# A change to a kernel

A Trainium2 kernel in Tile. Each change is traced through the code before it is run; then its result is given, and at the end why.

## The reference

~~~python
import jax, jax.numpy as jnp
from jax import lax
import numpy as np
D_MODEL = 2048
BATCH = 1
SEQ = 256
DEPTH = 1
N_HEADS = 16
HEAD_DIM = 128
D_LIN = N_HEADS * HEAD_DIM
CONV_QKV = 4
CHUNK = 64
POOL_WINDOWS = (2, 4, 8, 16)
N_POOL_GROUPS = len(POOL_WINDOWS)
D_POOL = D_MODEL
POOL_GROUP_DIM = D_POOL // N_POOL_GROUPS
D_FF = 5632
CONV_FFN = 3
EPS = 1e-6
D_IN_PROJ = 4 * D_LIN + 2 * N_HEADS + D_POOL + 2 * D_MODEL
kernel_name = "hybrid_gdn_pool_convglu_trunk"
def rmsnorm(x, w):
    xf = x.astype(jnp.float32)
    y = xf * lax.rsqrt(jnp.mean(xf * xf, axis=-1, keepdims=True) + EPS)
    return (y * w.astype(jnp.float32)).astype(x.dtype)
def l2norm(x):
    xf = x.astype(jnp.float32)
    return xf * lax.rsqrt(jnp.sum(xf * xf, axis=-1, keepdims=True) + EPS)
def causal_dwconv(x, w):
    width = w.shape[0]
    seq = x.shape[1]
    xp = jnp.pad(x, ((0, 0), (width - 1, 0), (0, 0)))
    y = xp[:, 0:seq] * w[0]
    for j in range(1, width):
        y = y + xp[:, j:j + seq] * w[j]
    return y
def gated_delta_rule(q, k, v, g, beta):
    f32 = jnp.float32
    q, k, v, g, beta = (t.astype(f32) for t in (q, k, v, g, beta))
    bsz, seq, nh, dk = q.shape
    dv = v.shape[-1]
    pad = (-seq) % CHUNK
    if pad:
        q, k, v = (jnp.pad(t, ((0, 0), (0, pad), (0, 0), (0, 0))) for t in (q, k, v))
        g, beta = (jnp.pad(t, ((0, 0), (0, pad), (0, 0))) for t in (g, beta))
    n_chunks = (seq + pad) // CHUNK
    def to_chunks(t):
        return t.reshape(bsz, n_chunks, CHUNK, nh, t.shape[-1]).transpose(0, 3, 1, 2, 4)
    q, k, v = to_chunks(q), to_chunks(k), to_chunks(v)
    g = g.reshape(bsz, n_chunks, CHUNK, nh).transpose(0, 3, 1, 2)
    beta = beta.reshape(bsz, n_chunks, CHUNK, nh).transpose(0, 3, 1, 2)
    g = jnp.cumsum(g, axis=-1)
    tril = jnp.tril(jnp.ones((CHUNK, CHUNK), dtype=bool))
    strict = jnp.tril(jnp.ones((CHUNK, CHUNK), dtype=bool), k=-1)
    diff = g[..., :, None] - g[..., None, :]
    decay = jnp.exp(jnp.where(tril, diff, -jnp.inf))
    k_beta = k * beta[..., None]
    v_beta = v * beta[..., None]
    lmat = jnp.where(strict, jnp.einsum('bhnid,bhnjd->bhnij', k_beta, k) * decay, 0.0)
    amat = lmat + jnp.eye(CHUNK, dtype=f32)
    rhs = jnp.concatenate([v_beta, k_beta * jnp.exp(g)[..., None]], axis=-1)
    sol = lax.linalg.triangular_solve(amat, rhs, left_side=True, lower=True, unit_diagonal=True)
    u_val = sol[..., :dv]
    w_cum = sol[..., dv:]
    attn_intra = jnp.einsum('bhnid,bhnjd->bhnij', q, k) * decay
    q_decay = q * jnp.exp(g)[..., None]
    k_to_end = k * jnp.exp(g[..., -1:] - g)[..., None]
    chunk_decay = jnp.exp(g[..., -1])
    xs = tuple(jnp.moveaxis(t, 2, 0) for t in (u_val, w_cum, q_decay, attn_intra, k_to_end, chunk_decay))
    def step(state, inp):
        u_c, w_c, qd_c, at_c, ke_c, dec_c = inp
        v_new = u_c - jnp.einsum('bhcd,bhdv->bhcv', w_c, state)
        o_c = jnp.einsum('bhcd,bhdv->bhcv', qd_c, state) + jnp.einsum('bhij,bhjv->bhiv', at_c, v_new)
        state = state * dec_c[..., None, None] + jnp.einsum('bhcd,bhcv->bhdv', ke_c, v_new)
        return state, o_c
    state0 = jnp.zeros((bsz, nh, dk, dv), dtype=f32)
    _, o = lax.scan(step, state0, xs)
    o = o.transpose(1, 0, 3, 2, 4).reshape(bsz, n_chunks * CHUNK, nh, dv)
    return o[:, :seq]
def causal_multiscale_pool(u):
    seq = u.shape[1]
    uf = u.astype(jnp.float32)
    cs = jnp.pad(jnp.cumsum(uf, axis=1), ((0, 0), (1, 0), (0, 0), (0, 0)))
    t = jnp.arange(seq)
    outs = []
    for gi, win in enumerate(POOL_WINDOWS):
        hi = cs[:, 1:, gi]
        lo = cs[:, jnp.maximum(t + 1 - win, 0), gi]
        cnt = jnp.minimum(t + 1, win).astype(jnp.float32)
        outs.append((hi - lo) / cnt[None, :, None])
    pooled = jnp.stack(outs, axis=2)
    return (pooled - uf).astype(u.dtype)
def setup_inputs(seed: int = 0) -> dict:
    key = jax.random.key(seed)
    ks = jax.random.split(key, 20)
    f32 = jnp.float32
    def nrm(k, shape, scale):
        return jax.random.normal(k, shape, f32) * scale
    def gain(k, shape):
        return 1.0 + 0.02 * jax.random.normal(k, shape, f32)
    x = jax.random.normal(ks[0], (BATCH, SEQ, D_MODEL), f32)
    a_init = jax.random.uniform(ks[4], (DEPTH, N_HEADS), f32, 1.0, 16.0)
    dt = jnp.exp(jax.random.uniform(ks[5], (DEPTH, N_HEADS), f32, np.log(1e-3), np.log(1e-1)))
    dt_bias = dt + jnp.log(-jnp.expm1(-dt))
    return {
        "x": x,
        "norm_mix_w": gain(ks[1], (DEPTH, D_MODEL)),
        "w_in": nrm(ks[2], (DEPTH, D_MODEL, D_IN_PROJ), D_MODEL ** -0.5),
        "conv_qkv_w": nrm(ks[3], (DEPTH, CONV_QKV, 3 * D_LIN), CONV_QKV ** -0.5),
        "a_log": jnp.log(a_init),
        "dt_bias": dt_bias,
        "gdn_norm_w": gain(ks[6], (DEPTH, HEAD_DIM)),
        "pool_w": nrm(ks[7], (DEPTH, N_POOL_GROUPS, POOL_GROUP_DIM, POOL_GROUP_DIM), POOL_GROUP_DIM ** -0.5),
        "pool_scale": gain(ks[8], (DEPTH, D_POOL)),
        "w_out": nrm(ks[9], (DEPTH, D_MODEL, D_MODEL), D_MODEL ** -0.5),
        "norm_ffn_w": gain(ks[10], (DEPTH, D_MODEL)),
        "w_up": nrm(ks[11], (DEPTH, D_MODEL, 2 * D_FF), D_MODEL ** -0.5),
        "conv_ffn_w": nrm(ks[12], (DEPTH, CONV_FFN, D_FF), CONV_FFN ** -0.5),
        "conv_ffn_b": nrm(ks[13], (DEPTH, D_FF), 0.02),
        "w_down": nrm(ks[14], (DEPTH, D_FF, D_MODEL), D_FF ** -0.5),
        "norm_final_w": gain(ks[15], (D_MODEL,)),
    }
def reference(x, norm_mix_w, w_in, conv_qkv_w, a_log, dt_bias, gdn_norm_w, pool_w, pool_scale,
              w_out, norm_ffn_w, w_up, conv_ffn_w, conv_ffn_b, w_down, norm_final_w):
    bsz, seq, _ = x.shape
    splits = np.cumsum([D_LIN, D_LIN, D_LIN, D_LIN, N_HEADS, N_HEADS, D_POOL, D_MODEL]).tolist()
    for l in range(DEPTH):
        h = rmsnorm(x, norm_mix_w[l])
        proj = jnp.einsum('bsd,de->bse', h, w_in[l])
        q, k, v, z, b_raw, a_raw, p_in, g_a, g_b = jnp.split(proj, splits, axis=-1)
        qkv = jax.nn.silu(causal_dwconv(jnp.concatenate([q, k, v], axis=-1), conv_qkv_w[l]))
        q, k, v = jnp.split(qkv, 3, axis=-1)
        q = l2norm(q.reshape(bsz, seq, N_HEADS, HEAD_DIM)) * (HEAD_DIM ** -0.5)
        k = l2norm(k.reshape(bsz, seq, N_HEADS, HEAD_DIM))
        v = v.reshape(bsz, seq, N_HEADS, HEAD_DIM)
        beta = jax.nn.sigmoid(b_raw.astype(jnp.float32))
        g_log = -jnp.exp(a_log[l].astype(jnp.float32)) * jax.nn.softplus(
            a_raw.astype(jnp.float32) + dt_bias[l].astype(jnp.float32))
        o = gated_delta_rule(q, k, v, g_log, beta).astype(x.dtype)
        o = rmsnorm(o, gdn_norm_w[l]) * jax.nn.silu(z.reshape(bsz, seq, N_HEADS, HEAD_DIM))
        y_a = o.reshape(bsz, seq, D_LIN)
        pooled = causal_multiscale_pool(p_in.reshape(bsz, seq, N_POOL_GROUPS, POOL_GROUP_DIM))
        y_b = jnp.einsum('bsgc,gcd->bsgd', pooled, pool_w[l]).reshape(bsz, seq, D_POOL) * pool_scale[l]
        mixed = jax.nn.sigmoid(g_a) * y_a + jax.nn.sigmoid(g_b) * y_b
        x = x + jnp.einsum('bsd,de->bse', mixed, w_out[l])
        h = rmsnorm(x, norm_ffn_w[l])
        gate, up = jnp.split(jnp.einsum('bsd,df->bsf', h, w_up[l]), 2, axis=-1)
        gate = causal_dwconv(gate, conv_ffn_w[l]) + conv_ffn_b[l]
        x = x + jnp.einsum('bsf,fd->bsd', jax.nn.gelu(gate, approximate=False) * up, w_down[l])
    return rmsnorm(x, norm_final_w)
_drawn_inputs = setup_inputs
def setup_inputs(seed=0):
    import zlib
    import numpy as np
    out = dict(_drawn_inputs(seed))
    spreads = {}
    factors = {'norm_mix_w': 3.73,
     'gdn_norm_w': 26.761,
     'pool_scale': 22.147,
     'norm_ffn_w': 15.191,
     'conv_ffn_b': 21.378,
     'norm_final_w': 7.545}
    for name, (base, spread) in spreads.items():
        noise = np.random.default_rng([zlib.crc32(name.encode()), seed]).standard_normal(out[name].shape)
        drawn = base * np.exp(spread * noise) if base else spread * noise
        out[name] = __import__('jax').numpy.asarray(drawn.astype(out[name].dtype))
    for name, factor in factors.items():
        out[name] = (out[name] * factor).astype(out[name].dtype)
    return out
~~~

## The kernel

This version passes the check below.

~~~python
from contextlib import ExitStack
import concourse.bass as bass
import concourse.tile as tile
from concourse import bass_utils, mybir
from concourse._compat import with_exitstack
F32 = mybir.dt.float32
F32R = mybir.dt.float32r
I32 = mybir.dt.int32
AF = mybir.ActivationFunctionType
ALU = mybir.AluOpType
P = 128
S = 256
D = 2048
NH = 16
KD = D // P
DFF = 5632
KF = DFF // P
EPS = 1e-6
WINDOWS = (2, 4, 8, 16)
PAD = 16
C_Q, C_K, C_V, C_Z = 0, 2048, 4096, 6144
C_B, C_P, C_GA, C_GB = 8192, 8224, 10272, 12320
B0 = 32
NR = P // B0
AHEAD = 2
WAIT = 5
@with_exitstack
def kernel_body(
    ctx: ExitStack,
    tc: tile.TileContext,
    x: bass.AP,
    norm_mix_w: bass.AP,
    w_in: bass.AP,
    conv_qkv_w: bass.AP,
    a_log: bass.AP,
    dt_bias: bass.AP,
    gdn_norm_w: bass.AP,
    pool_w: bass.AP,
    pool_scale: bass.AP,
    w_out: bass.AP,
    norm_ffn_w: bass.AP,
    w_up: bass.AP,
    conv_ffn_w: bass.AP,
    conv_ffn_b: bass.AP,
    w_down: bass.AP,
    norm_final_w: bass.AP,
    out: bass.AP,
):
    nc = tc.nc
    mm = nc.tensor.matmul
    cpool = ctx.enter_context(tc.tile_pool(name="cpool", bufs=1))
    big = ctx.enter_context(tc.tile_pool(name="big", bufs=1))
    wpool = ctx.enter_context(tc.tile_pool(name="wpool", bufs=3))
    dpool = ctx.enter_context(tc.tile_pool(name="dram", bufs=2, space=bass.MemoryType.DRAM))
    psm = ctx.enter_context(tc.tile_pool(name="psm", bufs=2, space=bass.MemoryType.PSUM))
    psg = ctx.enter_context(tc.tile_pool(name="psg", bufs=4, space=bass.MemoryType.PSUM))
    cnt = [0]
    def nm(s):
        cnt[0] += 1
        return f"{s}_{cnt[0]}"
    def pg(shape=(P, 512)):
        return psg.tile(list(shape), F32, tag="g", name=nm("psg"))
    def cols(w, base, nk):
        return [w[c * 256 : (c + 1) * 256, base : base + 512].rearrange("(k p) f -> p k f", p=P)
                for c in range(nk // 2)]
    srcs = []
    for g in range(4):
        for base in (C_K, C_Q, C_V, C_P, C_GB):
            srcs += cols(w_in[0], base + 512 * g, KD)
            if g == 0 and base == C_K:
                srcs += [w_in[0, c * 1024 : (c + 1) * 1024, C_B : C_B + P].rearrange("(k p) f -> p k f", p=P)
                         for c in range(2)]
        srcs += cols(pool_w[0, g], 0, 4)
        for base in (C_Z, C_GA):
            srcs += cols(w_in[0], base + 512 * g, KD)
    for c in range(4):
        srcs += cols(w_out[0], 512 * c, KD)
    for c in range(DFF // 512):
        srcs += cols(w_up[0], 512 * c, KD) + cols(w_up[0], DFF + 512 * c, KD)
    for c in range(4):
        srcs += cols(w_down[0], 512 * c, KF)
    made = []
    taken = [0]
    def weights():
        begin(taken[0] + AHEAD + 1)
        taken[0] += 1
        return made[taken[0] - 1]
    def begin(n):
        while len(made) < min(len(srcs), n):
            src = srcs[len(made)]
            shape = list(src.shape)
            raw = wpool.tile(shape, F32, tag="raw", name=nm("raw"), bufs=4)
            nc.sync.dma_start(raw, src)
            hi = wpool.tile(shape, F32R, tag="whi", name=nm("whi"))
            nc.scalar.copy(hi, raw)
            lo = wpool.tile(shape, F32R, tag="wlo", name=nm("wlo"))
            nc.vector.tensor_tensor(lo, raw, hi.bitcast(F32), op=ALU.subtract)
            made.append((hi, lo))
    side_work = [iter(())]
    def side():
        next(side_work[0], None)
    def drain():
        for _ in side_work[0]:
            pass
    def gemm_b(rh, rl, nk):
        ps = psm.tile([P, 4, S], F32, tag="m", name=nm("psm"))
        for c in range(nk // 2):
            hi, lo = weights()
            for kk in range(2):
                k = 2 * c + kk
                for f in range(4):
                    w = hi[:, kk, f * P : (f + 1) * P]
                    mm(ps[:, f, :], w, rh(k), start=(k == 0 and f % 2 == 0), stop=False,
                       skip_group_check=True)
                    mm(ps[:, f, :], w, rl(k), start=False, stop=False, skip_group_check=True)
                for f in range(4):
                    mm(ps[:, f, :], lo[:, kk, f * P : (f + 1) * P], rh(k), start=False,
                       stop=(k == nk - 1), skip_group_check=True)
                side()
        return ps
    def gemm_a(lh, ll, nk):
        ps = psm.tile([P, 2, 512], F32, tag="m", name=nm("psm"))
        for c in range(nk // 2):
            hi, lo = weights()
            for kk in range(2):
                k = 2 * c + kk
                for t in range(2):
                    mm(ps[:, t, :], lh(k, t), hi[:, kk, :], start=(k == 0), stop=False)
                    mm(ps[:, t, :], ll(k, t), hi[:, kk, :], start=False, stop=False)
                    mm(ps[:, t, :], lh(k, t), lo[:, kk, :], start=False, stop=(k == nk - 1))
                side()
        return ps
    ones = cpool.tile([P, P], F32, name="ones")
    nc.gpsimd.memset(ones, 1.0)
    ident = cpool.tile([P, P], F32, name="ident")
    nc.gpsimd.affine_select(ident, ones, pattern=[[-1, P]], compare_op=ALU.is_equal, fill=0.0, base=0,
                            channel_multiplier=1)
    epsx = cpool.tile([P, 2], F32, name="epsx")
    nc.gpsimd.memset(epsx, -0.5)
    def mtile(i, shape, dt, name):
        return big.tile(shape, dt, tag=f"m{i}", name=name)
    mix = tc.tile_pool(name="mix", bufs=1)
    mp = mix.__enter__()
    nmrows = mp.tile([KD, P], F32, tag="w1", name="nmrows")
    nc.scalar.dma_start(nmrows, norm_mix_w[0].rearrange("(r p) -> r p", p=P))
    x0 = []
    for c in range(4):
        xc = mtile(c, [P, 2, 512], F32, f"x0_{c}")
        nc.sync.dma_start(xc, x[0, :, c * 512 : (c + 1) * 512].rearrange("(t p) d -> p t d", p=P))
        x0.append(xc)
        begin(c + 1)
    nmw = cpool.tile([P, KD], F32, name="nmw")
    pv = pg()
    nc.tensor.transpose(pv[:, :KD], nmrows, ident[:KD, :KD])
    nc.vector.tensor_copy(nmw, pv[:, :KD])
    xhi = big.tile([P, KD, S], F32R, tag="xhi", name="xhi")
    xlo = big.tile([P, KD, S], F32R, tag="xlo", name="xlo")
    for k2 in range(KD // 2):
        pt = pg([P, 2, S])
        for kk in range(2):
            k = 2 * k2 + kk
            for t in range(2):
                nc.tensor.transpose(pt[:, kk, t * P : (t + 1) * P], x0[k // 4][:, t, (k % 4) * P : (k % 4 + 1) * P],
                                    ident)
        for kk in range(2):
            k = 2 * k2 + kk
            nc.scalar.activation(xhi[:, k, :], pt[:, kk, :], AF.Copy, scale=nmw[:, k : k + 1])
            nc.vector.scalar_tensor_tensor(xlo[:, k, :], pt[:, kk, :], nmw[:, k : k + 1], xhi[:, k, :].bitcast(F32),
                                           op0=ALU.mult, op1=ALU.subtract)
    def xh(k):
        return xhi[:, k, :]
    def xl(k):
        return xlo[:, k, :]
    ps_k0 = gemm_b(xh, xl, KD)
    NV = 16 + 16 + 1 + KF
    V_PS, V_FFN, V_GDN, V_CB = 0, 16, 32, 33
    vrows = mp.tile([NV, P], F32, tag="th", name="vrows")
    for off, n, src in ((V_PS, 16, pool_scale), (V_FFN, 16, norm_ffn_w), (V_GDN, 1, gdn_norm_w), (V_CB, KF, conv_ffn_b)):
        nc.scalar.dma_start(vrows[off : off + n, :], src[0].rearrange("(r p) -> r p", p=P))
    cqrows = mp.tile([96, 2, P], F32, tag="cy", bufs=2, name="cqrows")
    nc.scalar.dma_start(cqrows, conv_qkv_w.rearrange("o j (r p) -> (o j r) p", p=P)
                        .rearrange("(a q) p -> q a p", a=2))
    cfrows = mp.tile([66, 2, P], F32, tag="cy", bufs=2, name="cfrows")
    nc.scalar.dma_start(cfrows, conv_ffn_w.rearrange("o j (r p) -> (o j r) p", p=P)
                        .rearrange("(a q) p -> q a p", a=2))
    alb = cpool.tile([P, NH], F32, name="alb")
    nc.scalar.dma_start(alb, a_log[0].partition_broadcast(P))
    dtb = cpool.tile([P, NH], F32, name="dtb")
    nc.scalar.dma_start(dtb, dt_bias[0].partition_broadcast(P))
    vec = cpool.tile([P, NV], F32, name="vec")
    pv = pg()
    nc.tensor.transpose(pv[:, :NV], vrows, ident[:NV, :NV])
    nc.vector.tensor_copy(vec, pv[:, :NV])
    cqw = cpool.tile([P, 192], F32, name="cqw")
    pv = pg()
    for a in range(2):
        nc.tensor.transpose(pv[:, a * 96 : (a + 1) * 96], cqrows[:, a, :], ident[:96, :96])
    nc.vector.tensor_scalar(cqw, pv[:, :192], 0.5, None, op0=ALU.mult)
    cfw = cpool.tile([P, 132], F32, name="cfw")
    pv = pg()
    for a in range(2):
        nc.tensor.transpose(pv[:, a * 66 : (a + 1) * 66], cfrows[:, a, :], ident[:66, :66])
    nc.vector.tensor_copy(cfw, pv[:, :132])
    psh = cpool.tile([P, 16], F32, name="psh")
    nc.vector.tensor_scalar(psh, vec[:, V_PS : V_PS + 16], 0.5, None, op0=ALU.mult)
    gw4 = cpool.tile([P, 1], F32, name="gw4")
    nc.vector.tensor_scalar(gw4, vec[:, V_GDN : V_GDN + 1], 0.25, None, op0=ALU.mult)
    def rstd_rows(ssq, dst):
        ms = cpool.tile([P, 2], F32, name=nm("ms"))
        nc.vector.tensor_scalar(ms, ssq, 1.0 / D, EPS, op0=ALU.mult, op1=ALU.add)
        rs = cpool.tile([P, 2], F32, name=nm("rs"))
        nc.gpsimd.tensor_tensor(rs, ms, epsx, op=ALU.pow)
        if dst is None:
            return rs
        pr = pg()
        for t in range(2):
            dg = cpool.tile([P, P], F32, tag="diag", bufs=2, name=nm("diag"))
            nc.vector.tensor_scalar(dg, ident, rs[:, t : t + 1], None, op0=ALU.mult)
            mm(pr[:, t * P : (t + 1) * P], ones, dg, start=True, stop=True)
        nc.vector.tensor_copy(dst, pr[:, :S])
        return rs
    ssq4 = cpool.tile([P, 2, 4], F32, tag="ssq4", name="ssq4a")
    for c in range(4):
        for t in range(2):
            junk = cpool.tile([P, 512], F32, tag="sqj", name=nm("junk"))
            nc.scalar.activation(junk, x0[c][:, t, :], AF.Square, accum_out=ssq4[:, t, c : c + 1])
    ssq = cpool.tile([P, 2], F32, name="ssq")
    nc.vector.tensor_reduce(ssq, ssq4, axis=mybir.AxisListType.X, op=ALU.add)
    rb1 = cpool.tile([P, S], F32, tag="rb", name="rb1")
    rstd_rows(ssq, rb1)
    rb4 = rb1.unsqueeze(1).to_broadcast([P, 4, S])
    tri1 = mp.tile([P, 2, P], F32, name="tri1")
    nc.gpsimd.affine_select(tri1[:, 0, :], ones, pattern=[[1, P]], compare_op=ALU.is_ge, fill=0.0, base=0,
                            channel_multiplier=-1)
    nc.gpsimd.tensor_copy(tri1[:, 1, :], ones)
    low = mp.tile([P, P], F32, name="low")
    nc.gpsimd.affine_select(low, ones, pattern=[[-1, P]], compare_op=ALU.is_gt, fill=0.0, base=0,
                            channel_multiplier=1)
    onesr = mp.tile([P, P], F32R, name="onesr")
    nc.vector.tensor_copy(onesr, ones)
    lowr = mp.tile([P, P], F32R, name="lowr")
    nc.vector.tensor_copy(lowr, low)
    def same_block(b, name, tag):
        e = mp.tile([P, P // b, b], F32, tag=tag, name=name)
        o3 = ones.rearrange("p (n b) -> p n b", b=b)
        nc.gpsimd.affine_select(e, o3, pattern=[[-b, P // b], [0, b]], compare_op=ALU.is_ge, fill=0.0,
                                base=0, channel_multiplier=1)
        nc.gpsimd.affine_select(e, e, pattern=[[b, P // b], [0, b]], compare_op=ALU.is_ge, fill=0.0,
                                base=b - 1, channel_multiplier=-1)
        return e
    eb = same_block(B0, "eb", "eb")
    idb = mp.tile([P, 8, B0], F32, name="idb")
    for cq in range(4):
        pr = slice(32 * cq, 32 * cq + 32)
        nc.gpsimd.affine_select(idb[pr], ones[pr, 0:1].unsqueeze(2).to_broadcast([32, 8, B0]),
                                pattern=[[-1, 8], [1, B0]], compare_op=ALU.is_equal, fill=0.0, base=-8 * cq,
                                channel_multiplier=0)
    tio = mp.tile([P, PAD], F32, name="tio")
    nc.gpsimd.iota(tio, pattern=[[1, PAD]], base=1, channel_multiplier=0, allow_small_or_imprecise_dtypes=True)
    icnt = mp.tile([P, 4, PAD], F32, name="icnt")
    for g, w in enumerate(WINDOWS):
        nc.vector.tensor_scalar(icnt[:, g, :], tio, float(w), None, op0=ALU.min)
    nc.vector.reciprocal(icnt, icnt)
    pba = pg([P, S])
    for c in range(2):
        hi, lo = weights()
        for kk in range(8):
            k = 8 * c + kk
            mm(pba, hi[:, kk, :], xhi[:, k, :], start=(k == 0), stop=False)
            mm(pba, hi[:, kk, :], xlo[:, k, :], start=False, stop=False)
            mm(pba, lo[:, kk, :], xhi[:, k, :], start=False, stop=(k == KD - 1))
    bat = mp.tile([32, S], F32, tag="u", name="bat")
    nc.vector.tensor_tensor(bat, pba[:32, :], rb1[:32, :], op=ALU.mult)
    pbt = pg([P, 2, 32])
    for t in range(2):
        nc.tensor.transpose(pbt[:, t, :], bat[:, t * P : (t + 1) * P], ident[:32, :32])
    beta = mp.tile([P, 2, NH], F32, name="beta")
    nc.scalar.activation(beta, pbt[:, :, 0:NH], AF.Tanh, scale=0.5)
    nc.vector.tensor_scalar(beta, beta, 0.5, 0.5, op0=ALU.mult, op1=ALU.add)
    av = mp.tile([P, 2, NH], F32, name="av")
    nc.vector.tensor_tensor(av, pbt[:, :, NH : 2 * NH], dtb.unsqueeze(1).to_broadcast([P, 2, NH]), op=ALU.add)
    na = mp.tile([P, 2, NH], F32, name="na")
    nc.vector.tensor_scalar(na, av, -1.0, None, op0=ALU.mult)
    nc.vector.tensor_tensor(na, na, av, op=ALU.min)
    uu = mp.tile([P, 2, NH], F32, name="uu")
    nc.scalar.activation(uu, na, AF.Exp)
    s1 = mp.tile([P, 2, NH], F32, name="s1")
    nc.vector.tensor_scalar(s1, uu, 2.0, None, op0=ALU.add)
    nc.vector.reciprocal(s1, s1)
    nc.vector.tensor_tensor(s1, s1, uu, op=ALU.mult)
    s2 = mp.tile([P, 2, NH], F32, name="s2")
    nc.vector.tensor_tensor(s2, s1, s1, op=ALU.mult)
    lp = mp.tile([P, 2, NH], F32, name="lp")
    nc.vector.tensor_scalar(lp, s2, 2.0 / 19.0, 2.0 / 17.0, op0=ALU.mult, op1=ALU.add)
    for n in (15, 13, 11, 9, 7, 5, 3, 1):
        nc.vector.tensor_tensor(lp, lp, s2, op=ALU.mult)
        nc.vector.tensor_scalar(lp, lp, 2.0 / n, None, op0=ALU.add)
    nc.vector.tensor_tensor(lp, lp, s1, op=ALU.mult)
    nc.vector.tensor_scalar(av, av, 0.0, None, op0=ALU.max)
    nc.vector.tensor_tensor(lp, lp, av, op=ALU.add)
    ea = mp.tile([P, NH], F32, name="ea")
    nc.scalar.activation(ea, alb, AF.Exp)
    nc.vector.tensor_scalar(ea, ea, -1.0, None, op0=ALU.mult)
    glog = mp.tile([P, 2, NH], F32, name="glog")
    nc.vector.tensor_tensor(glog, lp, ea.unsqueeze(1).to_broadcast([P, 2, NH]), op=ALU.mult)
    ghi = mp.tile([P, 2, NH], F32R, name="ghi")
    nc.vector.tensor_copy(ghi, glog)
    glo = mp.tile([P, 2, NH], F32, name="glo")
    nc.vector.tensor_tensor(glo, glog, ghi.bitcast(F32), op=ALU.subtract)
    half = mp.tile([P, 2, 1], F32, name="half")
    nc.gpsimd.memset(half, 0.5)
    mhi = []
    mlo = []
    def conv_silu(ps, kind, g, dst):
        gs = mp.tile([P, 4, S], F32, tag="th", name=nm("cgs"))
        nc.vector.tensor_tensor(gs, ps, rb4, op=ALU.mult)
        y = mp.tile([P, 4, S], F32, tag="cy", bufs=2, name=nm("cy"))
        for f in range(4):
            r = kind * 16 + 4 * g + f
            def w(j):
                return cqw[:, j * 48 + r : j * 48 + r + 1]
            nc.scalar.activation(y[:, f, :], gs[:, f, :], AF.Copy, scale=w(3))
            for j in (2, 1, 0):
                s = 3 - j
                nc.vector.scalar_tensor_tensor(y[:, f, s:], gs[:, f, : S - s], w(j), y[:, f, s:],
                                               op0=ALU.mult, op1=ALU.add)
        th = mp.tile([P, 4, S], F32, tag="th", name=nm("th"))
        nc.scalar.activation(th, y, AF.Tanh)
        nc.vector.scalar_tensor_tensor(dst, th, 1.0, y, op0=ALU.add, op1=ALU.mult)
    def gdn(g, kq, vT, res):
        ga0 = mp.tile([P, 4, 512], F32, tag="ga0", name=nm("ga0"))
        ga1 = mp.tile([P, 4, 256], F32, tag="ga1", name=nm("ga1"))
        vt = mp.tile([P, 2, 4, P], F32, tag="vt", name=nm("vt"))
        ssk = mp.tile([P, 2, 4], F32, tag="ssk", name=nm("ssk"))
        nk = mp.tile([P, 2, 4], F32, tag="nk", name=nm("nk"))
        sj = mp.tile([P, 2, 4], F32, tag="sj", name=nm("sj"))
        dec0 = mp.tile([P, 4, S], F32, tag="dec0", name=nm("dec0"))
        dec1 = mp.tile([P, 4, P], F32, tag="dec1", name=nm("dec1"))
        for hp in range(2):
            h0 = 2 * hp
            rx = []
            for part, gp in (("h", ghi.bitcast(F32)), ("l", glo)):
                r0 = mp.tile([P, 2, 2, P], F32R, tag="r0" + part, name=nm("r0"))
                r1 = mp.tile([P, 2, P], F32R, tag="r1" + part, name=nm("r1"))
                for i in range(2):
                    hh = 4 * g + h0 + i
                    nc.vector.tensor_scalar(r0[:, i], tri1, gp[:, 0, hh : hh + 1], None, op0=ALU.mult)
                    nc.vector.tensor_scalar(r1[:, i], tri1[:, 0, :], gp[:, 1, hh : hh + 1], None, op0=ALU.mult)
                rx.append((r0, r1))
            yield
            pd0 = pg([P, 2, S])
            pd1 = pg([P, 2, P])
            for n, (r0, r1) in enumerate(rx):
                mm(pd0, lowr, r0, start=(n == 0), stop=False, skip_group_check=True)
                mm(pd1, lowr, r1, start=(n == 0), stop=(n == 1), skip_group_check=True)
            for n, (r0, r1) in enumerate(rx):
                mm(pd0[:, :, P:S], onesr, r1, start=False, stop=(n == 1), skip_group_check=True)
            nc.scalar.activation(dec0[:, h0 : h0 + 2, :], pd0, AF.Exp)
            nc.scalar.activation(dec1[:, h0 : h0 + 2, :], pd1, AF.Exp)
            for d in (dec0[:, h0 : h0 + 2, 0:P], dec1[:, h0 : h0 + 2, :]):
                nc.gpsimd.affine_select(d, d, pattern=[[0, 2], [1, P]], compare_op=ALU.is_ge, fill=0.0, base=0,
                                        channel_multiplier=-1)
            yield
        for hp in range(2):
            h0 = 2 * hp
            hs = slice(h0, h0 + 2)
            grams = []
            for h in (h0, h0 + 1):
                pg0 = pg()
                mm(pg0, kq[:, h, 0, 0:P], kq[:, h, :, :], start=True, stop=True)
                pg1 = pg([P, 2, P])
                mm(pg1, kq[:, h, 0, P:S], kq[:, h, :, P:S], start=True, stop=True)
                jk = mp.tile([P, P], F32, tag="jk", name=nm("jk"))
                for t, src in ((0, pg0[:, 0:P]), (1, pg1[:, 0, :])):
                    nc.vector.tensor_tensor_reduce(jk, src, ident, scale=1.0, scalar=0.0, op0=ALU.mult,
                                                   op1=ALU.add, accum_out=ssk[:, t, h : h + 1])
                grams.append((pg0, pg1))
                yield
            nc.vector.tensor_scalar(ssk[:, :, hs], ssk[:, :, hs], EPS, None, op0=ALU.add)
            nc.gpsimd.tensor_tensor(nk[:, :, hs], ssk[:, :, hs], half.to_broadcast([P, 2, 2]), op=ALU.pow)
            nc.vector.reciprocal(sj[:, :, hs], ssk[:, :, hs])
            nc.vector.tensor_tensor(sj[:, :, hs], sj[:, :, hs], beta[:, :, 4 * g + h0 : 4 * g + h0 + 2], op=ALU.mult)
            for h in (h0, h0 + 1):
                pg0, pg1 = grams[h - h0]
                nc.vector.scalar_tensor_tensor(ga0[:, h, :].rearrange("p (a s) -> p a s", a=2),
                                               pg0.rearrange("p (a s) -> p a s", a=2), sj[:, 0, h : h + 1],
                                               dec0[:, h, :].unsqueeze(1).to_broadcast([P, 2, S]),
                                               op0=ALU.mult, op1=ALU.mult)
                nc.vector.scalar_tensor_tensor(ga1[:, h, :].rearrange("p (a s) -> p a s", a=2),
                                               pg1, sj[:, 1, h : h + 1],
                                               dec1[:, h, :].unsqueeze(1).to_broadcast([P, 2, P]),
                                               op0=ALU.mult, op1=ALU.mult)
                yield
        def lt(h, t):
            return ga0[:, h, 0:P] if t == 0 else ga1[:, h, 0:P]
        cd = mp.tile([P, 2, 2, 2, B0], F32, tag="cd", name=nm("cd"))
        for r in range(NR):
            rs = slice(B0 * r, B0 * (r + 1))
            for t, gt in ((0, ga0), (1, ga1)):
                nc.gpsimd.tensor_copy(cd[rs, :, t], gt[rs, :, rs].rearrange("p (a i) c -> p a i c", a=2))
        cdd = dpool.tile([8, P, B0], F32, tag="cdd", name=nm("cdd"))
        nc.sync.dma_start(cdd.rearrange("q p i -> p q i"), cd.rearrange("p a t i c -> p (a t i) c"))
        lb = mp.tile([P, B0, B0], F32, tag="T", name=nm("lb"))
        for cq in range(4):
            nc.sync.dma_start(lb[32 * cq : 32 * cq + 32], cdd.rearrange("q (r j) i -> (q r) j i", j=B0))
        yield
        for h in (0, 1):
            pvt = pg([P, 2, P])
            for t in range(2):
                nc.tensor.transpose(pvt[:, t, :], vT[:, h, t * P : (t + 1) * P], ident)
            for t in range(2):
                nc.scalar.activation(vt[:, t, h, :], pvt[:, t, :], AF.Copy, scale=nk[:, t, h : h + 1])
            yield
        for h in (2, 3):
            yield
            pvt = pg([P, 2, P])
            for t in range(2):
                nc.tensor.transpose(pvt[:, t, :], vT[:, h, t * P : (t + 1) * P], ident)
            for t in range(2):
                nc.scalar.activation(vt[:, t, h, :], pvt[:, t, :], AF.Copy, scale=nk[:, t, h : h + 1])
        for _ in range(WAIT):
            yield
        tb = mp.tile([P, 8, B0], F32, tag="tb", name=nm("tb"))
        tmp = mp.tile([P, 8, B0], F32, tag="tmp", name=nm("tmp"))
        nc.vector.tensor_copy(tb, idb)
        for j in range(B0 - 1):
            tv = tmp[:, :, j + 1 :]
            nc.vector.tensor_tensor(tv, lb[:, j, j + 1 :].unsqueeze(1).to_broadcast([P, 8, B0 - 1 - j]),
                                    tb[:, :, j : j + 1].to_broadcast([P, 8, B0 - 1 - j]), op=ALU.mult)
            nc.vector.tensor_tensor(tb[:, :, j + 1 :], tb[:, :, j + 1 :], tv, op=ALU.subtract)
            if j % 3 == 2:
                yield
        tbd = dpool.tile([32, 4, 8 * B0], F32, tag="tbd", name=nm("tbd"))
        for cq in range(4):
            nc.sync.dma_start(tbd[:, cq], tb[32 * cq : 32 * cq + 32].rearrange("p c i -> p (c i)"))
        tct = mp.tile([P, 8, B0], F32, tag="r1l", name=nm("tct"))
        nc.sync.dma_start(tct, tbd.rearrange("(q r) a (c i) -> q (r a c) i", q=8, i=B0).rearrange("q p i -> p q i"))
        for _ in range(WAIT + 1):
            yield
        tcm = mp.tile([P, 8, B0], F32, tag="r1h", name=nm("tcm"))
        nc.vector.transpose(tcm.rearrange("p q c -> p (q c)"), tct.rearrange("p q c -> p (q c)"))
        Ta = mp.tile([P, 8, P], F32, tag="T", name=nm("T"))
        TTa = mp.tile([P, 8, P], F32, tag="TT", name=nm("TT"))
        for hf in range(2):
            for tc_, dst in ((tcm, Ta), (tct, TTa)):
                qs = slice(4 * hf, 4 * hf + 4)
                nc.gpsimd.tensor_tensor(dst[:, qs].rearrange("p q (r c) -> p q r c", c=B0),
                                        tc_[:, qs].unsqueeze(2).to_broadcast([P, 4, NR, B0]),
                                        eb.unsqueeze(1).to_broadcast([P, 4, NR, B0]), op=ALU.mult)
            yield
        probs = [(t, i) for t in range(2) for i in range(2)]
        T = [Ta[:, 4 * hp : 4 * hp + 4].rearrange("p (t i) c -> p t i c", t=2) for hp in range(2)]
        TT = [TTa[:, 4 * hp : 4 * hp + 4].rearrange("p (t i) c -> p t i c", t=2) for hp in range(2)]
        U = []
        for hp in range(2):
            pu = pg([P, 2, 2, P])
            for t, i in probs:
                mm(pu[:, t, i, :], lt(2 * hp + i, t), T[hp][:, t, i, :], start=True, stop=True)
            u = mp.tile([P, 2, 2, P], F32, tag="U", bufs=2, name=nm("U"))
            nc.scalar.copy(u, pu)
            U.append(u)
            yield
        for hp in range(2):
            px = pg([P, 2, 2, P])
            for t, i in probs:
                mm(px[:, t, i, :], TT[hp][:, t, i, :], U[hp][:, t, i, :], start=True, stop=True)
            for o in (0, 64):
                nc.vector.tensor_scalar(T[hp][o + 32 : o + 64, :, :, o : o + 32],
                                        px[o + 32 : o + 64, :, :, o : o + 32], -1.0, None, op0=ALU.mult)
            yield
        for hp in range(2):
            pt = pg([P, 2, 2, P])
            for t, i in probs:
                nc.tensor.transpose(pt[:, t, i, :], T[hp][:, t, i, :], ident)
            nc.scalar.copy(TT[hp], pt)
            yield
        lo, up = slice(0, 64), slice(64, 128)
        U = []
        for hp in range(2):
            pu = pg([P, 2, 2, 64])
            for t, i in probs:
                mm(pu[up, t, i, :], lt(2 * hp + i, t)[lo, up], T[hp][lo, t, i, lo], start=True, stop=True)
            u = mp.tile([P, 2, 2, 64], F32, tag="U", bufs=2, name=nm("U"))
            nc.scalar.copy(u[up], pu[up])
            U.append(u)
        yield
        for hp in range(2):
            px = pg([P, 2, 2, 64])
            for t, i in probs:
                mm(px[lo, t, i, :], U[hp][up, t, i, :], TT[hp][up, t, i, up], start=True, stop=True)
            nc.vector.tensor_scalar(TT[hp][lo, :, :, up], px[lo], -1.0, None, op0=ALU.mult)
        yield
        w1 = mp.tile([P, 4, P], F32, tag="w1", name=nm("w1"))
        w2 = mp.tile([P, 4, P], F32, tag="w2", name=nm("w2"))
        pw = pg([P, 4, P])
        for h in range(4):
            mm(pw[:, h, :], TT[h // 2][:, 0, h % 2, :], vt[:, 0, h, :], start=True, stop=True)
        nc.scalar.copy(w1, pw)
        yield
        pr = pg([P, 4, P])
        for h in range(4):
            mm(pr[:, h, :], ga0[:, h, P : 2 * P], w1[:, h, :], start=True, stop=True)
        nc.vector.tensor_tensor(vt[:, 1], vt[:, 1], pr, op=ALU.subtract)
        yield
        pw = pg([P, 4, P])
        for h in range(4):
            mm(pw[:, h, :], TT[h // 2][:, 1, h % 2, :], vt[:, 1, h, :], start=True, stop=True)
        nc.scalar.copy(w2, pw)
        yield
        on = mp.tile([P, 4, S], F32, tag="dec0", name=nm("on"))
        ro = mp.tile([P, 2, 4], F32, tag="ro", name=nm("ro"))
        pos = []
        o2 = []
        for hp in range(2):
            hs = slice(2 * hp, 2 * hp + 2)
            po = pg([P, 2, S])
            for i in range(2):
                h = 2 * hp + i
                mm(po[:, i, :], w1[:, h, :], ga0[:, h, 256:512], start=(i == 0), stop=False,
                   skip_group_check=True)
                mm(po[:, i, P:S], w2[:, h, :], ga1[:, h, P : 2 * P], start=False, stop=True,
                   skip_group_check=True)
            q2 = kq[:, hs, 1, :]
            nc.gpsimd.tensor_tensor(q2, q2, q2, op=ALU.mult)
            nc.gpsimd.tensor_scalar(q2, q2, EPS * P, None, op0=ALU.mult)
            o2 = kq[:, hs, 0, :]
            nc.scalar.activation(o2, po, AF.Square, scale=float(P) ** -0.5)
            nc.gpsimd.tensor_tensor(o2, o2, q2, op=ALU.add)
            nc.scalar.copy(on[:, hs, :], po)
            yield
        yield
        pn = pg([P, 2, 4])
        for t in range(2):
            for h in range(4):
                mm(pn[:, t, h : h + 1], kq[:, h, 0, t * P : (t + 1) * P], ones[:, 0:1], start=True, stop=True)
        nc.vector.tensor_scalar(ro, pn, EPS * EPS * P, None, op0=ALU.add)
        nc.gpsimd.tensor_tensor(ro, ro, epsx[:, 0:1].unsqueeze(2).to_broadcast([P, 2, 4]), op=ALU.pow)
        row = dpool.tile([P, 8], F32, tag="row", name=nm("row"))
        nc.sync.dma_start(row, ro.rearrange("p t h -> p (t h)"))
        rob = mp.tile([P, 8 * P], F32, tag="T", name=nm("rob"))
        nc.sync.dma_start(rob, row.rearrange("k q -> (k q)").partition_broadcast(P))
        for _ in range(WAIT + 2):
            yield
        for hp in range(2):
            oh = on[:, 2 * hp : 2 * hp + 2, :].rearrange("p i (t k) -> p i t k", t=2)
            rv = rob.rearrange("p (k t h) -> p h t k", t=2, h=4)[:, 2 * hp : 2 * hp + 2]
            nc.gpsimd.tensor_tensor(oh, oh, rv, op=ALU.mult)
        res.append(on)
    for g in range(4):
        kq = mp.tile([P, 4, 2, S], F32, tag="kq", bufs=1, name=nm("kq"))
        vT = mp.tile([P, 4, S], F32, tag="vT", bufs=1, name=nm("vT"))
        for kind, dst in ((1, kq[:, :, 0, :]), (0, kq[:, :, 1, :]), (2, vT)):
            ps = ps_k0 if kind == 1 and g == 0 else gemm_b(xh, xl, KD)
            conv_silu(ps, kind, g, dst)
        res = []
        side_work[0] = gdn(g, kq, vT, res)
        win = WINDOWS[g]
        ps = gemm_b(xh, xl, KD)
        phi = mp.tile([P, 4, S], F32R, tag="phi", name=nm("phi"))
        plo = mp.tile([P, 4, S], F32R, tag="plo", name=nm("plo"))
        for hf in range(2):
            fs = slice(2 * hf, 2 * hf + 2)
            u = mp.tile([P, 2, PAD + S], F32, tag="u", name=nm("u"))
            nc.gpsimd.memset(u[:, :, 0:PAD], 0.0)
            nc.vector.tensor_tensor(u[:, :, PAD:], ps[:, fs, :], rb4[:, fs, :], op=ALU.mult)
            src = u
            sh = 1
            k = 0
            while sh < win:
                nx = mp.tile([P, 2, PAD + S], F32, tag=f"ws{k % 2}", name=nm("ws"))
                if 2 * sh < win:
                    nc.gpsimd.memset(nx[:, :, 0:sh], 0.0)
                nc.gpsimd.tensor_tensor(nx[:, :, sh:], src[:, :, sh:], src[:, :, : PAD + S - sh], op=ALU.add)
                src = nx
                sh *= 2
                k += 1
            pl = mp.tile([P, 2, PAD + S], F32, tag=f"ws{k % 2}", name=nm("pl"))[:, :, PAD:]
            nc.gpsimd.tensor_scalar(pl, src[:, :, PAD:], 1.0 / win, None, op0=ALU.mult)
            nc.gpsimd.tensor_tensor(pl[:, :, 0:PAD], src[:, :, PAD : 2 * PAD],
                                    icnt[:, g, :].unsqueeze(1).to_broadcast([P, 2, PAD]), op=ALU.mult)
            nc.gpsimd.tensor_tensor(pl, pl, u[:, :, PAD:], op=ALU.subtract)
            nc.scalar.copy(phi[:, fs, :], pl)
            nc.vector.tensor_tensor(plo[:, fs, :], pl, phi[:, fs, :].bitcast(F32), op=ALU.subtract)
        ps = gemm_b(xh, xl, KD)
        tb = mp.tile([P, 4, S], F32, tag="th", name=nm("tb"))
        nc.vector.tensor_tensor(tb, ps, rb4, op=ALU.mult)
        nc.scalar.activation(tb, tb, AF.Tanh, scale=0.5)
        ps = gemm_b(lambda k: phi[:, k, :], lambda k: plo[:, k, :], 4)
        yb = mp.tile([P, 4, S], F32, tag="cy", bufs=2, name=nm("yb"))
        for f in range(4):
            nc.scalar.activation(yb[:, f, :], ps[:, f, :], AF.Copy, scale=psh[:, 4 * g + f : 4 * g + f + 1])
        nc.vector.scalar_tensor_tensor(yb, tb, 1.0, yb, op0=ALU.add, op1=ALU.mult)
        ps = gemm_b(xh, xl, KD)
        tz = mp.tile([P, 4, S], F32, tag="th", name=nm("tz"))
        sz = mp.tile([P, 4, S], F32, tag="cy", bufs=2, name=nm("sz"))
        nc.vector.tensor_tensor(sz, ps, rb4, op=ALU.mult)
        nc.scalar.activation(tz, sz, AF.Tanh, scale=0.5)
        nc.vector.scalar_tensor_tensor(sz, tz, 1.0, sz, op0=ALU.add, op1=ALU.mult)
        ps = gemm_b(xh, xl, KD)
        ta = mp.tile([P, 4, S], F32, tag="th", name=nm("ta"))
        nc.vector.tensor_tensor(ta, ps, rb4, op=ALU.mult)
        nc.scalar.activation(ta, ta, AF.Tanh, scale=0.5)
        nc.vector.scalar_tensor_tensor(sz, ta, 1.0, sz, op0=ALU.add, op1=ALU.mult)
        drain()
        nc.vector.scalar_tensor_tensor(sz, res[0], gw4, sz, op0=ALU.mult, op1=ALU.mult)
        nc.vector.tensor_tensor(sz, sz, yb, op=ALU.add)
        mh = mtile(g, [P, 4, S], F32R, f"mhi{g}")
        ml = mtile(4 + g, [P, 4, S], F32R, f"mlo{g}")
        nc.scalar.copy(mh, sz)
        nc.vector.tensor_tensor(ml, sz, mh.bitcast(F32), op=ALU.subtract)
        mhi.append(mh)
        mlo.append(ml)
    mix.__exit__(None, None, None)
    def at(tiles):
        return lambda k, t: tiles[k // 4][:, k % 4, t * P : (t + 1) * P]
    fp = ctx.enter_context(tc.tile_pool(name="ffn", bufs=1))
    xt = fp.tile([P, 2, D], F32, name="xt")
    nc.scalar.dma_start(xt, x[0].rearrange("(t p) d -> p t d", p=P))
    fhi = big.tile([P, KD, S], F32R, tag="xhi", name="fhi")
    flo = big.tile([P, KD, S], F32R, tag="xlo", name="flo")
    ssq4 = cpool.tile([P, 2, 4], F32, tag="ssq4", name="ssq4b")
    for c in range(4):
        ps = gemm_a(at(mhi), at(mlo), KD)
        xs = xt[:, :, c * 512 : (c + 1) * 512]
        nc.vector.tensor_tensor(xs, xs, ps, op=ALU.add)
        for t in range(2):
            jk = cpool.tile([P, 512], F32, tag="sqj", name=nm("sqj"))
            nc.scalar.activation(jk, xs[:, t, :], AF.Square, accum_out=ssq4[:, t, c : c + 1])
        for k2 in range(2):
            pt = pg([P, 2, S])
            for kk in range(2):
                k = 4 * c + 2 * k2 + kk
                for t in range(2):
                    nc.tensor.transpose(pt[:, kk, t * P : (t + 1) * P], xt[:, t, k * P : (k + 1) * P], ident)
            for kk in range(2):
                k = 4 * c + 2 * k2 + kk
                nw = vec[:, V_FFN + k : V_FFN + k + 1]
                nc.scalar.activation(fhi[:, k, :], pt[:, kk, :], AF.Copy, scale=nw)
                nc.vector.scalar_tensor_tensor(flo[:, k, :], pt[:, kk, :], nw, fhi[:, k, :].bitcast(F32),
                                               op0=ALU.mult, op1=ALU.subtract)
    ssq2 = cpool.tile([P, 2], F32, name="ssq2")
    nc.vector.tensor_reduce(ssq2, ssq4, axis=mybir.AxisListType.X, op=ALU.add)
    rb2 = cpool.tile([P, S], F32, tag="rb", name="rb2")
    rstd_rows(ssq2, rb2)
    hhi = []
    hlo = []
    rb2b = rb2.unsqueeze(1).to_broadcast([P, 4, S])
    for c in range(DFF // 512):
        ps = gemm_b(lambda k: fhi[:, k, :], lambda k: flo[:, k, :], KD)
        gs = fp.tile([P, 4, S], F32, tag="gs", bufs=2, name=nm("gs"))
        nc.vector.tensor_tensor(gs, ps, rb2b, op=ALU.mult)
        y = fp.tile([P, 4, S], F32, tag="y", name=nm("y"))
        for f in range(4):
            r = 4 * c + f
            nc.vector.tensor_scalar(y[:, f, :], gs[:, f, :], cfw[:, 2 * KF + r : 2 * KF + r + 1],
                                    vec[:, V_CB + r : V_CB + r + 1], op0=ALU.mult, op1=ALU.add)
            for j in (1, 0):
                s = 2 - j
                nc.vector.scalar_tensor_tensor(y[:, f, s:], gs[:, f, : S - s], cfw[:, j * KF + r : j * KF + r + 1],
                                               y[:, f, s:], op0=ALU.mult, op1=ALU.add)
        nc.scalar.activation(y, y, AF.Gelu)
        nc.gpsimd.tensor_tensor(y, y, rb2b, op=ALU.mult)
        ps = gemm_b(lambda k: fhi[:, k, :], lambda k: flo[:, k, :], KD)
        nc.vector.tensor_tensor(gs, ps, y, op=ALU.mult)
        if c < 4:
            hh = mtile(c, [P, 4, S], F32R, f"hhi{c}")
            hl = mtile(4 + c, [P, 4, S], F32R, f"hlo{c}")
        else:
            hh = fp.tile([P, 4, S], F32R, name=f"hhi{c}")
            hl = fp.tile([P, 4, S], F32R, name=f"hlo{c}")
        nc.scalar.copy(hh, gs)
        nc.vector.tensor_tensor(hl, gs, hh.bitcast(F32), op=ALU.subtract)
        hhi.append(hh)
        hlo.append(hl)
    nfin = big.tile([P, D], F32, tag="xhi", name="nfin")
    nc.scalar.dma_start(nfin, norm_final_w.partition_broadcast(P))
    ssq5 = cpool.tile([P, 2, 4], F32, name="ssq5")
    for c in range(4):
        ps = gemm_a(at(hhi), at(hlo), KF)
        xs = xt[:, :, c * 512 : (c + 1) * 512]
        nc.vector.tensor_tensor(xs, xs, ps, op=ALU.add)
        for t in range(2):
            jk = cpool.tile([P, 512], F32, tag="sqj", name=nm("sqj"))
            nc.scalar.activation(jk, xs[:, t, :], AF.Square, accum_out=ssq5[:, t, c : c + 1])
    ssq6 = cpool.tile([P, 2], F32, name="ssq6")
    nc.vector.tensor_reduce(ssq6, ssq5, axis=mybir.AxisListType.X, op=ALU.add)
    rs = rstd_rows(ssq6, None)
    for c in range(4):
        for t in range(2):
            xs = xt[:, t, c * 512 : (c + 1) * 512]
            nc.vector.scalar_tensor_tensor(xs, xs, rs[:, t : t + 1], nfin[:, c * 512 : (c + 1) * 512],
                                           op0=ALU.mult, op1=ALU.mult)
            nc.sync.dma_start(out[0, t * P : (t + 1) * P, c * 512 : (c + 1) * 512], xs)
_INS = ["x", "norm_mix_w", "w_in", "conv_qkv_w", "a_log", "dt_bias", "gdn_norm_w", "pool_w", "pool_scale",
        "w_out", "norm_ffn_w", "w_up", "conv_ffn_w", "conv_ffn_b", "w_down", "norm_final_w"]
_OUTS = [((1, 256, 2048), "float32")]
def kernel(**inputs):
    import numpy as _np
    import concourse.bacc as _bacc
    import concourse.tile as _tile
    from concourse import mybir as _mybir
    from concourse.bass_utils import run_bass_kernel_spmd as _run
    nc = _bacc.Bacc("TRN2", target_bir_lowering=False, num_devices=1)
    arrays, args = {}, []
    for name in _INS:
        a = _np.ascontiguousarray(inputs[name])
        if a.dtype.kind in "iu":
            a = a.astype(_np.int64)
        arrays[f"in_{name}_dram"] = a
        args.append(nc.dram_tensor(f"in_{name}_dram", a.shape, _mybir.dt.from_np(a.dtype), kind="ExternalInput").ap())
    for i, (shape, dtype) in enumerate(_OUTS):
        dt = _mybir.dt.from_np(_np.dtype(dtype))
        args.append(nc.dram_tensor(f"out_{i}_dram", shape, dt, kind="ExternalOutput").ap())
    with _tile.TileContext(nc, schedule_with_timeline_sim=True) as tc:
        kernel_body(tc, *args)
    r = _run(nc, [arrays], core_ids=[0])
    got = tuple(r.results[0][f"out_{i}_dram"] for i in range(len(_OUTS)))
    return got[0]
~~~

## The check

Each version is built for the chip and then run in the instruction-level simulator with its race detector on. The run must end, and the outputs must be finite and agree with the reference within bounds. A version can fail by a data race, a semaphore race, a deadlock, NaN or inf, wrong values, a read of memory that it has not written, or a refusal by the build. The simulator fills memory that was never written with NaN and refuses most reads of bytes that still belong to an earlier tile. Tile gives a tile its slot at its first write; tiles of one tag take their slots in the order in which the code first writes them, while other ready work may be reordered; a deadlock over slots is found when the kernel is built.

## Change 1, to the kernel above

~~~diff
--- before.py
+++ after.py
@@ -550,10 +550,11 @@
         kq = mp.tile([P, 4, 2, S], F32, tag="kq", bufs=1, name=nm("kq"))
         vT = mp.tile([P, 4, S], F32, tag="vT", bufs=1, name=nm("vT"))
         for kind, dst in ((1, kq[:, :, 0, :]), (0, kq[:, :, 1, :]), (2, vT)):
+            if kind == 2:
+                res = []
+                side_work[0] = gdn(g, kq, vT, res)
             ps = ps_k0 if kind == 1 and g == 0 else gemm_b(xh, xl, KD)
             conv_silu(ps, kind, g, dst)
-        res = []
-        side_work[0] = gdn(g, kq, vT, res)
         win = WINDOWS[g]
         ps = gemm_b(xh, xl, KD)
         phi = mp.tile([P, 4, S], F32R, tag="phi", name=nm("phi"))
~~~

### Trace

1. The diff, one hunk. The lines `res = []` and `side_work[0] = gdn(g, kq, vT, res)` move from after the `kind` loop into it, under `if kind == 2`, ahead of the V `gemm_b` and its `conv_silu`. Touched: reads of `kq` and `vT`, tag "g" of `psg` (4 slots), tag "m" of `psm` (2 slots), the `mp` tags that `gdn` allocates, and the tags "th" and "cy" of `conv_silu`. No shape changes.

2. How far the generator advances inside the V gemm. `gdn` is a generator, so the assignment traces nothing. `gemm_b` calls `side()` once per `kk`, with `nk // 2 = 8` chunks of 2, so 16 calls. Each call runs the body up to the next `yield`. For g = 0 the generator is fresh. For g = 1..3 the earlier one was exhausted by `drain()`, so the count is again 16.

3. Counting yields from the top of `gdn`:
- Decay loop, 2 per `hp`: calls 1 to 4.
- Gram loop, `hp` = 0: two in the `grams` loop and two in the `ga0`/`ga1` loop, calls 5 to 8. `hp` = 1: calls 9 to 12.
- The `cd`, `cdd`, `lb` block and its `yield`: call 13.
- `for h in (0, 1)`: call 14 traces `nc.tensor.transpose(pvt[:, t, :], vT[:, h, t * P : (t + 1) * P], ident)` for h = 0, and call 15 does so for h = 1.
- `for h in (2, 3)` opens with `yield`: call 16 traces nothing. Heads 2 and 3 fall into calls 17 and 18, made in the P gemm.

4. Is `kq` written before calls 5 to 12 read it? The loop order is kind 1, 0, 2. `conv_silu(ps, 1, ...)` writes `kq[:, :, 0, :]` and `conv_silu(ps, 0, ...)` writes `kq[:, :, 1, :]`, both before `if kind == 2` fires. The gram matmuls on `kq[:, h, :, :]` therefore follow both writes. `ghi`, `glo`, `tri1`, `beta` and `half` are written before the `g` loop. Closed by the tuple order.

5. Is `vT` written before calls 14 and 15 read it? Its only writer is `nc.vector.scalar_tensor_tensor(dst, th, 1.0, y, ...)`, the last line of `conv_silu(ps, kind, g, dst)` with `dst = vT`. That call is traced after `gemm_b` returns, that is after call 16. Calls 14 and 15 occur at k = 13 and k = 14 of the V gemm. In trace order four transposes read `vT[:, 0, :]` and `vT[:, 1, :]`, 2 × 256 × 4 = 2048 bytes per partition, while the tile has no write in its history. Tile draws dependencies from traced accesses, so these reads get no edge from a writer. The later write comes after them as write-after-read.

6. What those bytes hold. At g = 0 the tag "vT" has had no tile, so the bytes were never written under this name. At g = 1..3, `bufs=1` means the one slot belongs to the previous group's `vT`. The first offence is g = 0, call 14, h = 0, t = 0. A slot is given at the first write, and this tile is read before it has one. The builder's handling of that case is not printed. The printed lines show a read of a tile before any write.

7. Do PSUM slots jam before that point? Calls 2 and 4 take `pd0` and `pd1`, released after the `Exp` activations. Calls 5 and 6 take four "g" tiles (`pg0`, `pg1` twice), all 4 slots. They are released by the `ga0`/`ga1` writes of calls 7 and 8, which need only `sj`, `dec0` and `dec1`. None of these depends on the V `ps`. No other `pg()` is traced between them, since `gemm_b` uses tag "m". The V `ps` takes the "m" slot of the K gemm, freed once `gs = ps * rb4` has read it. No cycle forms.

8. SBUF tags. `gdn` uses neither "th" nor "cy", so `conv_silu` after call 16 does not wait on it. Tag "T" holds `lb` from call 13 until the substitution loop ends, then `Ta`, in written order. Across groups, `ga0`, `dec0` and `vt` of group g−1 have their last readers traced by `drain()` and the `res[0]` line, before group g begins. `res` is filled at the latest by `drain()`, ahead of `res[0]`.

9. Engines and operands. No instruction is added and no wait is removed. The same instructions interleave 16 calls earlier. `pvt` is its own PSUM tile, apart from the accumulating `ps` banks, so the transposes clear no written-bits of the V group.

10. Weighing. The `kq` reads, slots and banks close. The `vT` read for heads 0 and 1 precedes its only write on every schedule, first at g = 0. NaN or wrong `vt`, `w1` and output would be downstream of it. A refusal at build time for a tile read without a slot is possible but rests on unprinted code. The forecast is failure by a read of unwritten memory at the `vT[:, 0, 0:P]` transpose.

Verdict before the run: it reads memory that it has not written, or goes out of bounds (chance of passing: 2 in 100).

### Result

The version produced NaN or inf.

~~~text
NonfiniteError: psg_155_1238 has 16384 nan elements, 100%
~~~

## Trying a fix

Step 5 found this fault: `psg_155_1238` bears the name that `pg()` gives, likely `pvt`, and 16384 nan elements are 128 × 128, one transpose of an unwritten `vT` head. A repair must hold calls 14 to 16 back from `vT` until its `conv_silu` is traced.

~~~diff
--- before.py
+++ after.py
@@ -405,4 +405,6 @@
             nc.sync.dma_start(lb[32 * cq : 32 * cq + 32], cdd.rearrange("q (r j) i -> (q r) j i", j=B0))
         yield
+        for _ in range(3):
+            yield
         for h in (0, 1):
             pvt = pg([P, 2, P])
~~~

Call 13 still ends after `lb`; the three new yields take up calls 14, 15 and 16, so the first `vT` transpose is call 17, in the P gemm, after `conv_silu` has written `vT`. No tile or slot is added, and `drain()` runs whatever is left. The remaining risk is a fault in the earlier interleaving that the NaN hid; the slot orders in steps 7 and 8 make one unlikely. Chance of passing: 92 in 100.

The patched version passed the check.

The run confirms that holding the transposes until call 17 gives finite, matching outputs; no chip run was made. The number in the message identifies the tile: counting the `nm` calls from the start of the kernel, the 155th is the first `pvt` of g = 0, made in call 14 for head 0. The patch cures the fault. It moves the work of calls 14 and 15 into the P gemm (call 16 traced nothing before either), while calls 1 to 13 are still traced within the V gemm. The literal 3 is enough only while the V gemm makes at most 16 `side()` calls. No other place needs mending.

## Why change 1 failed

A generator's instructions are traced where `side()` or `drain()` advances it, and Tile draws dependencies from traced accesses, so a read traced before its tile's write gets no edge from it. In the original kernel `side_work[0] = gdn(g, kq, vT, res)` stood after the V `conv_silu`, which protected these transposes.

A chip would be harmed too (not run): heads 0 and 1 of `vt` would come from stale bytes.

The trace in hindsight. Steps 3 and 5 decided it. One clause of step 9 is false, "no wait is removed": as step 5 itself says, the transposes of heads 0 and 1 lose the edge from the write of `vT`, and with it the wait that the original kernel had there. The clause of step 8 that `conv_silu` does not wait on `gdn` holds for the tags alone: by step 5 its write of `vT` comes after the reads of those transposes. Steps 6 and 10 left open how unprinted builder code treats a tile read before its first write. The result settles it: the build accepted the kernel, the read of `vT` was not refused, and the fault was reported as NaN in the PSUM tile `pvt` of head 0. Step 10 and the verdict thus had the cause right but the reported kind of failure wrong. The trace named no second fault, and the patched version's pass showed none.

To carry over. When a change starts a side generator earlier, count its yields against the `side()` calls of the host loop, and check for each tile it reads that the write is traced before the call that reads it.
